# A change to a kernel

A Trainium2 kernel in Tile. Each change is traced through the code before it is run; then its result is given, and at the end why.

## The inputs

From the reference program:

~~~python
D_MODEL = 1024
BATCH = 1
SEQ = 256
DEPTH = 4
CHUNK = 64
N_MIXERS = 3
N_RET = (DEPTH + 2) // 3
N_CONV = (DEPTH + 1) // 3
N_SB = DEPTH // 3
RET_HEADS = 4
RET_DK = D_MODEL // RET_HEADS
RET_DV = 2 * D_MODEL // RET_HEADS
ROPE_BASE = 10000.0
CONV_WIDTH = 31
SB_HEADS = 16
SB_DH = D_MODEL // SB_HEADS
SB_BLOCK = 128
D_FF = 4 * D_MODEL
EPS = 1e-6
kernel_name = "hybrid_ret_conv_stickbreak_trunk"
_drawn_inputs = setup_inputs
def setup_inputs(seed: int = 0) -> dict:
    key = jax.random.key(seed)
    ks = iter(jax.random.split(key, 32))
    f32 = jnp.float32
    def nrm(shape, scale):
        return jax.random.normal(next(ks), shape, f32) * scale
    def gain(shape):
        return 1.0 + 0.02 * jax.random.normal(next(ks), shape, f32)
    D = D_MODEL
    return {
        "x": jax.random.normal(next(ks), (BATCH, SEQ, D), f32),
        "norm_mix": gain((DEPTH, D)),
        "norm_ffn": gain((DEPTH, D)),
        "ret_w_in": nrm((N_RET, D, 6 * D), D ** -0.5),
        "ret_q_norm": gain((N_RET, RET_DK)),
        "ret_k_norm": gain((N_RET, RET_DK)),
        "ret_gn_w": gain((N_RET, 2 * D)),
        "ret_gn_b": nrm((N_RET, 2 * D), 0.01),
        "ret_w_out": nrm((N_RET, 2 * D, D), (2 * D) ** -0.5),
        "conv_pw1_w": nrm((N_CONV, D, 2 * D), D ** -0.5),
        "conv_pw1_b": nrm((N_CONV, 2 * D), 0.01),
        "conv_dw_w": nrm((N_CONV, CONV_WIDTH, D), CONV_WIDTH ** -0.5),
        "conv_dw_b": nrm((N_CONV, D), 0.01),
        "conv_ln_w": gain((N_CONV, D)),
        "conv_ln_b": nrm((N_CONV, D), 0.01),
        "conv_pw2_w": nrm((N_CONV, D, D), D ** -0.5),
        "conv_pw2_b": nrm((N_CONV, D), 0.01),
        "sb_w_in": nrm((N_SB, D, 3 * D), D ** -0.5),
        "sb_q_norm": gain((N_SB, SB_DH)),
        "sb_k_norm": gain((N_SB, SB_DH)),
        "sb_w_out": nrm((N_SB, D, D), D ** -0.5),
        "ffn_w1": nrm((DEPTH, D, D_FF), D ** -0.5),
        "ffn_w2": nrm((DEPTH, D_FF, D), D_FF ** -0.5),
        "final_norm": gain((D,)),
    }
def setup_inputs(seed=0):
    import zlib
    import numpy as np
    out = dict(_drawn_inputs(seed))
    spreads = {}
    factors = {'ret_q_norm': 3.941,
     'ret_k_norm': 3.81,
     'ret_gn_w': 3.886,
     'ret_gn_b': 7.832,
     'conv_pw1_b': 8.0,
     'conv_dw_b': 5.859,
     'conv_ln_w': 5.426,
     'conv_ln_b': 8.0,
     'conv_pw2_b': 7.444,
     'sb_q_norm': 28.374,
     'sb_k_norm': 27.884,
     'final_norm': 8.431}
    for name, (base, spread) in spreads.items():
        noise = np.random.default_rng([zlib.crc32(name.encode()), seed]).standard_normal(out[name].shape)
        drawn = base * np.exp(spread * noise) if base else spread * noise
        out[name] = __import__('jax').numpy.asarray(drawn.astype(out[name].dtype))
    for name, factor in factors.items():
        out[name] = (out[name] * factor).astype(out[name].dtype)
    return out
~~~

## The kernel

This version passes the check below. Parts that the changes do not touch are left out, as marked.

~~~python
import numpy as np
from contextlib import ExitStack
import concourse.bass as bass
import concourse.tile as tile
from concourse import mybir
from concourse._compat import with_exitstack
F32 = mybir.dt.float32
F32R = mybir.dt.float32r
I32 = mybir.dt.int32
AF = mybir.ActivationFunctionType
ALU = mybir.AluOpType
AX = mybir.AxisListType
P = 128
D = 1024
S = 256
DFF = 4096
DEPTH = 4
NM = 3
RH = 4
DK = 256
DV = 512
CH = 64
CW = 31
SH = 16
DH = 64
EPS = 1e-6
DST = 6
SB_ORDER = (
    "p00 p01 r p02 p03 p10 n0 p11 p12 p13 t0 p20 n1 l0 s0 p21 w02 p22 p23 n2 w00 t1 p30 l1 p31 p32 s1"
    " w01 w12 p33 w10 t2 w11 v00 n3 l2 s2 v01 w22 v02 v03 t3 w20 v10 l3 v11 s3 w32 w21 v12 v13 w31 w30"
    " m0 m1",
    "m2 m3",
)
PET = (2, 3, 4, 5, 6, 7)
DVT = (0, 1)
NG = 8
HW = S + NG - 1
HL = S + CW
RAWW = 8 * HW
MANUAL = {mybir.EngineType.DVE, mybir.EngineType.PE, mybir.EngineType.Pool, mybir.EngineType.Activation}
NEG = -1e30
def _b_pair(name, l, c0, nkb):
    return [(name, l, "b", kb, c0) for kb in range(nkb)]
def _plan():
    u = []
    for i in range(DEPTH):
        kind, j = i % NM, i // NM
        if kind == 0:
            for h in range(RH):
                if i == h == 0:
                    u += [("ret_w_in", j, "qk", kb, 0) for kb in range(4)]
                    continue
                u += _b_pair("ret_w_in", j, h * DK, 2)
# ... lines 54 to 83 left out
PLAN = _plan()
NUNIT = len(PLAN)
UPC = 2
NCHUNK = NUNIT // UPC
# ... lines 88 to 98 left out
        o.reshape(P, nk, nc_)[...] = blk.reshape(nk, P, nc_).transpose(1, 0, 2)
    return out
def _param_cols():
    off, cols = 0, {}
    def add(key, n):
        nonlocal off
        cols[key] = off
        off += n
    add("norm_mix", DEPTH * 8)
# ... lines 108 to 114 left out
    add("pw1b", 16)
    add("dww", len(DVT) * CW)
    add("dwp", len(PET) * NG * 4)
    add("dwb", 8)
    add("lnw", 8)
# ... lines 120 to 125 left out
PCOL, NPCOL = _param_cols()
NP0 = 2 * DEPTH * 8
def _pack_params(inp):
    out = np.zeros((P, NPCOL), np.float32)
    def put(key, vec):
        v = vec.reshape(-1, P).T
        out[:, PCOL[key] : PCOL[key] + v.shape[1]] = v
    put("norm_mix", inp["norm_mix"])
    put("norm_ffn", inp["norm_ffn"])
# ... lines 135 to 141 left out
    dw = inp["conv_dw_w"][0]
    for i, t in enumerate(DVT):
        out[:, PCOL["dww"] + i * CW : PCOL["dww"] + (i + 1) * CW] = dw[:, t * P : (t + 1) * P].T
    for i, t in enumerate(PET):
        for g in range(NG):
            for s in range(4):
                if g + s:
                    v = dw[g + NG * s - 1, t * P : (t + 1) * P].reshape(4, 32).T
                    o = PCOL["dwp"] + (i * NG + g) * 4
                    out[32 * s : 32 * s + 32, o : o + 4] = v
    put("dwb", inp["conv_dw_b"][0])
# ... lines 153 to 160 left out
def _const_cols():
    off, cols = 0, {}
    for key, n in [
        ("id", P), ("neg", P), ("U", P), ("m1", P), ("sc", 4), ("o32", 32), ("id32", 32), ("sel", 4),
        ("cos", S), ("sin", S), ("D", RH * 384),
    ]:
        cols[key] = off
        off += n
    return cols, off
CCOL, NCCOL = _const_cols()
def _consts():
    out = np.zeros((P, NCCOL), np.float32)
    def put(key, a):
        out[:, CCOL[key] : CCOL[key] + a.shape[1]] = a
    r = np.arange(P)
# ... lines 176 to 180 left out
    put("id32", np.tile(np.eye(32), (4, 1)))
    put("sel", (r[:, None] // 32 == np.arange(4)[None, :]) / 32)
    put("sc", np.tile(np.array([[1 / 1024, 1 / 512, 1 / 256, 1 / 128]]), (P, 1)))
# ... lines 184 to 189 left out
    key, tok = t[:, None], t[None, :]
    same = key // CH == tok // CH
# ... lines 192 to 196 left out
    return out
def v3(ap, a, b):
    return ap.rearrange("p (a b) -> p a b", a=a, b=b)
class Trunk:
    def __init__(self, ctx, tc, xT, w, prm, cst, out):
        self.tc, self.nc = tc, tc.nc
        self.w_d, self.out_d, self.x_d = w, out, xT
        pool = lambda name, bufs, **k: ctx.enter_context(tc.tile_pool(name=name, bufs=bufs, **k))
        self.cp = pool("cp", 1)
        self.raw = pool("raw", 3)
# ... lines 207 to 212 left out
        self.prp = pool("prp", 3)
# ... lines 214 to 220 left out
        self.prm0 = self.cp.tile([P, NP0], F32, name="prm0", tag="prm0")
        self.prm = self.cp.tile([P, NPCOL - NP0], F32, name="prm", tag="prm")
        self.cst = self.cp.tile([P, NCCOL], F32, name="cst", tag="cst")
        self.rawt = self.raw.tile([P, RAWW], F32, name="raw0", tag="raw")
        self.raw1 = self.raw.tile([P, RAWW], F32, name="raw1", tag="raw")
        self.ones = self.cp.tile([P, 512], mybir.dt.bfloat16, name="ones", tag="ones")
# ... lines 227 to 229 left out
        for p in range(4):
            t = self.cp.tile([P, 512], F32, name=f"x{p}", tag=f"x{p}")
# ... lines 232 to 242 left out
    def warm(self, n):
        ps = self.mis()
        for _ in range(n):
            self.tc.keep_in_program_order(
                self.nc.tensor.matmul(ps, self.ones[:, :P], self.ones, start=True, stop=True, skip_group_check=True)
            )
    def nm(self, s):
        self.n += 1
        return f"{s}_{self.n}"
    def c(self, key, n, o=0):
        return self.cst[:, CCOL[key] + o : CCOL[key] + o + n]
    def p(self, key, o=0, n=1):
        a = PCOL[key] + o
        return self.prm0[:, a : a + n] if a < NP0 else self.prm[:, a - NP0 : a - NP0 + n]
    def sc(self, k):
        return self.c("sc", 1, {1024: 0, 512: 1, 256: 2, 128: 3}[k])
    def acc(self):
        return self.acc_p.tile([P, 512], F32, name=self.nm("acc"), tag="acc")
    def mis(self):
        return self.mis_p.tile([P, 512], F32, name=self.nm("mis"), tag="mis")
    def bigt(self, dt=F32):
        return self.big.tile([P, 512], dt, name=self.nm("big"), tag="big")
    def tmp(self, n=512, dt=F32):
        return self.t2.tile([P, 512], dt, name=self.nm("t2"), tag="t2")[:, :n]
    def col(self, n, tag):
        return self.colp.tile([P, n], F32, name=self.nm(tag), tag=tag)
    def unit(self, key):
        nc = self.nc
        assert PLAN[self.un] == key, (PLAN[self.un], key)
        o = self.un % UPC
        if o == 0 and self.un:
            self.rawt = self.raw1
            if self.un > UPC:
                self.rawt = self.raw.tile([P, RAWW], F32, name=self.nm("raw"), tag="raw")
                n = 1024 if self.un < 4 * UPC else UPC * 1024
                for o in range(0, UPC * 1024, n):
                    nc.sync.dma_start(self.rawt[:, o : o + n], self.w_d[self.un // UPC][:, o : o + n])
            i = self.un // UPC - DST
            if 0 <= i < RH:
                n = CCOL["D"] + i * 384
                self.tc.keep_in_program_order(nc.sync.dma_start(self.cst[:, n : n + 384], self.cst_d[:, n : n + 384]))
        o = self.un % UPC
        src = self.rawt[:, o * 1024 : (o + 1) * 1024]
        hi = self.wp.tile([P, 1024], F32R, name=self.nm("wh"), tag="wh")
        lo = self.wp.tile([P, 1024], F32R, name=self.nm("wl"), tag="wl")
        n = 512 if self.un < 2 * UPC else 1024
        for i in range(0, 1024, n):
            s = slice(i, i + n)
            nc.scalar.copy(hi[:, s], src[:, s])
            nc.vector.tensor_sub(lo[:, s], src[:, s], hi[:, s])
        self.un += 1
        return hi, lo
    def unit_raw(self, key, tiles):
        assert PLAN[self.un] == key, (PLAN[self.un], key)
        o = self.un % UPC * 1024
        for t in tiles:
            self.nc.sync.dma_start(t, self.w_d[self.un // UPC][:, o : o + 512])
            o += 512
        self.un += 1
        return tiles
    def table(self, name):
        self.tc.keep_in_program_order(self.nc.scalar.preload_act_table_set(name))
    def split(self, src, eng="act"):
        nc = self.nc
        o = self.bigt(F32R)
        (nc.scalar.copy if eng == "act" else nc.vector.tensor_copy)(o[:, :S], src)
        nc.vector.tensor_sub(o[:, S:], src, o[:, :S])
        return o
# ... lines 311 to 325 left out
    def colsum(self, dst, src, sc, start=True, stop=True):
        return self.nc.tensor.matmul(dst, src, sc, start=start, stop=stop, skip_group_check=True)
    def bcast(self, cols, tag, bufs=2):
        nc = self.nc
        ps = self.mis()
        for t in range(2):
            nc.tensor.matmul(
                ps[:, t * P : (t + 1) * P], cols[:, t : t + 1].to_broadcast([P, P]), self.id, start=True, stop=True
            )
        b = self.bc.tile([P, S], F32, name=self.nm(tag), tag=tag, bufs=bufs)
        nc.scalar.copy(b, ps[:, :S])
        return b
    def bcast_1(self, c, tag):
        nc = self.nc
        ps = self.mis()
        nc.tensor.matmul(ps[:, :P], c.to_broadcast([P, P]), self.id, start=True, stop=True)
        b = self.bc.tile([P, P], F32, name=self.nm(tag), tag=tag, bufs=1)
        nc.scalar.copy(b, ps[:, :P])
        return b
    def b2(self, b):
        return b.unsqueeze(1).to_broadcast([P, 2, S])
    def norm_begin(self):
        self.z = [None] * 8
        self.sq = None
    def norm_pair(self, p, wkey, wo, sq=True):
        nc = self.nc
        x = self.x[p]
        if wkey is not None:
            for j in range(2):
                s = slice(j * S, (j + 1) * S)
                wc = self.p(wkey, wo + 2 * p + j)
                z = self.zp.tile([P, 512], F32R, name=self.nm("z"), tag=f"z{2 * p + j}")
# ... lines 358 to 364 left out
    def norm_sq(self, p):
        nc = self.nc
        q = self.tmp()
        nc.scalar.activation(out=q, in_=self.x[p], func=AF.Square)
        if self.sq is None:
            self.sq = q
        else:
            a = self.tmp()
            (nc.vector if p == 3 and self.quick else nc.gpsimd).tensor_add(a, self.sq, q)
            self.sq = a
    def norm_r(self, halves=True):
        nc = self.nc
        sq, n = self.sq, 2
# ... lines 378 to 380 left out
        ps = self.mis()
# ... lines 382 to 389 left out
    def zs(self, k):
        return self.z[k]
    def mm_b(self, ps, w, acts, k0, first, last, before=None):
        nc = self.nc
        wh, wl = v3(w[0], 4, 256), v3(w[1], 4, 256)
        for kk in range(4):
            if before is not None:
                before(kk)
            a = acts(k0 + kk)
            ah, al = a[:, :S], a[:, S:]
            for m in range(2):
                o = ps[:, m * S : (m + 1) * S]
                cs = slice(m * P, (m + 1) * P)
                st = first and kk == 0 and m == 0
                en = last and kk == 3
                kw = dict(skip_group_check=True)
                nc.tensor.matmul(o, wh[:, kk, cs], ah, start=st, stop=False, **kw)
                nc.tensor.matmul(o, wh[:, kk, cs], al, start=False, stop=False, **kw)
                nc.tensor.matmul(o, wl[:, kk, cs], ah, start=False, stop=en, **kw)
    def mm_n(self, ps, w, acts, k0, first, last, ms):
        nc = self.nc
        wh, wl = v3(w[0], 4, 256), v3(w[1], 4, 256)
        kw = dict(skip_group_check=True)
        for kk in range(4):
            a = acts(k0 + kk)
            for m in ms:
                o = ps[m][:, :S]
                cs = slice(m * P, (m + 1) * P)
                nc.tensor.matmul(o, wh[:, kk, cs], a[:, :S], start=first and kk == 0, stop=False, **kw)
                nc.tensor.matmul(o, wh[:, kk, cs], a[:, S:], start=False, stop=False, **kw)
                nc.tensor.matmul(o, wl[:, kk, cs], a[:, :S], start=False, stop=last and kk == 3, **kw)
    def mm_w(self, ps, w, acts, k0, first, last):
        nc = self.nc
        wh, wl = v3(w[0], 4, 256), v3(w[1], 4, 256)
        kw = dict(skip_group_check=True)
        for kk in range(4):
            a = acts(k0 + kk)
            for m in range(2):
                cs = slice(m * P, (m + 1) * P)
                nc.tensor.matmul(ps[m], wh[:, kk, cs], a, start=first and kk == 0, stop=False, **kw)
                nc.tensor.matmul(ps[m][:, :S], wl[:, kk, cs], a[:, :S], start=False, stop=last and kk == 3, **kw)
    def pair_b(self, name, l, c0, acts, nkb=2):
        ps = self.acc()
        for kb in range(nkb):
            w = self.unit((name, l, "b", kb, c0))
            self.mm_b(ps, w, acts, kb * 4, kb == 0, kb == nkb - 1)
        return ps
    def pair_w(self, name, l, c0, acts, nkb=2):
        nc = self.nc
        ps = [self.acc(), self.acc()]
        for kb in range(nkb):
            w = self.unit((name, l, "b", kb, c0))
            self.mm_w(ps, w, acts, kb * 4, kb == 0, kb == nkb - 1)
        return self.sum_w(ps)
    def sum_w(self, ps):
        nc = self.nc
        o = self.tmp()
        for m in range(2):
            s = slice(m * S, (m + 1) * S)
            nc.scalar.copy(o[:, s], ps[m][:, S:])
            nc.vector.tensor_add(o[:, s], ps[m][:, :S], o[:, s])
        return o
    def pairs_qk(self, name, l, c0):
        nc = self.nc
        ps = [[self.acc(), self.acc()], [self.mis(), self.mis()]]
        kw = dict(skip_group_check=True)
# ... lines 456 to 467 left out
    def res_pairs(self, name, l, acts, nkb, group, evac, before=None):
        for g in range(4 // group):
            ps = [self.acc() for _ in range(group)]
            for kb in range(nkb):
                if before is not None:
                    before(kb)
                for p in range(group):
                    w = self.unit((name, l, "b", kb, (g * group + p) * 256))
                    self.mm_b(ps[p], w, acts, kb * 4, kb == 0, kb == nkb - 1)
                    if kb == nkb - 1:
                        evac(g * group + p, ps[p])
# ... lines 479 to 539 left out
    def final_sum(self, q, m):
        for t in range(2):
            self.tc.keep_in_program_order(self.colsum(
                self.fst[:, t : t + 1], q[:, m * S + t * P : m * S + (t + 1) * P], self.sc(1024), False, m == 1
            ))
    def turn(self, p, xw, js=(0, 1), ts=(1, 0)):
        nc = self.nc
        for j in js:
            for t in ts:
                c = (p % 2) * S + j * P
                self.tc.keep_in_program_order(
                    nc.tensor.transpose(self.rows[t][:, c : c + P], xw[:, j * S + t * P : j * S + (t + 1) * P], self.id)
                )
# ... lines 553 to 555 left out
        ps = [self.acc(), self.acc()]
# ... lines 557 to 600 left out
    def retention(self, j, nxt):
# ... lines 602 to 669 left out
        for h in range(RH):
# ... lines 671 to 675 left out
            for t in range(2):
# ... lines 677 to 684 left out
                else:
# ... lines 686 to 689 left out
                    vt += [vh, vl]
            v.append(vt)
            ps = self.mis()
            for e in range(2):
                s = e * S
                nc.tensor.matmul(ps[:, :S], k[h][:, s : s + P], q[h][:, s : s + S], start=e == 0, stop=e == 1)
            for e in range(2):
# ... lines 697 to 699 left out
                )
            a = self.tmp(S), self.bigt()[:, :P]
            for t, (c0, c1) in enumerate(((0, S), (S, S + P))):
                nc.vector.scalar_tensor_tensor(
                    out=a[t], in0=ps[:, c0:c1], scalar=ck[:, t * 4 + h : t * 4 + h + 1],
                    in1=self.c("D", c1 - c0, h * 384 + c0), op0=ALU.mult, op1=ALU.mult,
                )
            A.append((self.split(a[0]), a[1]))
        y = []
        for h in range(RH):
            yb = [self.mis(), self.mis()]
            for d in range(4):
                o = yb[d // 2][:, (d % 2) * S : (d % 2 + 1) * S]
                ds = slice(d * P, (d + 1) * P)
                (vh, vl, v1), (a0, a1) = v[h], A[h]
                kw = dict(skip_group_check=True)
# ... lines 716 to 720 left out
            for e in range(2):
                s = self.tmp()
                nc.scalar.activation(out=s, in_=yb[e], func=AF.Square)
                sq.append(s)
            ss = self.tmp()
            nc.gpsimd.tensor_add(ss, sq[0], sq[1])
            sh = self.tmp(S)
            nc.gpsimd.tensor_add(sh, ss[:, :S], ss[:, S:])
            vr = self.mis()
            for t in range(2):
                self.colsum(vr[:, t : t + 1], sh[:, t * P : (t + 1) * P], self.sc(512))
            m = self.col(2, "vm2")
            fh = v3(fq, 2, 4)[:, :, h]
            nc.vector.tensor_mul(m, vr[:, :2], v3(fq2, 2, 4)[:, :, h])
            nc.vector.tensor_scalar(out=m, in0=m, scalar1=EPS, scalar2=None, op0=ALU.add)
            rs = self.rsqrt(m, 2, "v")
            G = self.col(2, "G")
            nc.vector.tensor_mul(G, rs, fh)
            sg = []
            for p in range(2):
                ps = self.pair_b("ret_w_in", j, 4 * D + h * DV + p * 256, self.zs)
                t = self.tmp()
                nc.vector.tensor_mul(v3(t, 2, S), v3(ps, 2, S), self.b2(rb))
                s = self.bigt()
                nc.scalar.activation(out=s, in_=t, func=AF.Silu)
                sg.append(s)
                if p == 0:
                    Gb = self.bcast(G, "Gb")
            for e in range(2):
                u = self.tmp()
                nc.vector.tensor_mul(v3(u, 2, S), v3(yb[e], 2, S), self.b2(Gb))
                a = self.tmp()
                for f in range(2):
                    cc = h * 4 + e * 2 + f
                    s = slice(f * S, (f + 1) * S)
                    nc.scalar.activation(
                        out=a[:, s], in_=u[:, s], func=AF.Identity,
                        scale=self.p(("gw", j), cc), bias=self.p(("gb", j), cc),
                    )
                pr = self.tmp()
                nc.vector.tensor_mul(pr, a, sg[e])
                y += [self.split(pr[:, :S], "dve"), self.split(pr[:, S:], "dve")]
        self.out_proj("ret_w_out", j, y, 4, 2, nxt)
    def out_begin(self, nxt, bias=None):
        nc = self.nc
        self.norm_begin()
        def evac(p, ps):
            x = self.x[p]
            if bias is None:
                nc.vector.tensor_add(x, ps, x)
            else:
                for f in range(2):
                    s = slice(f * S, (f + 1) * S)
                    nc.vector.scalar_tensor_tensor(
                        out=x[:, s], in0=ps[:, s], scalar=self.p(bias, 2 * p + f), in1=x[:, s],
                        op0=ALU.add, op1=ALU.add,
                    )
            self.norm_pair(p, *nxt)
        return evac
    def out_proj(self, name, l, y, nkb, group, nxt, bias=None, before=None):
        self.res_pairs(name, l, lambda k: y[k], nkb, group, self.out_begin(nxt, bias), before)
    def mm_a(self, ps, w, kb):
        nc = self.nc
        wh, wl = v3(w[0], 2, 512), v3(w[1], 2, 512)
        for kk in range(2):
            k = kb * 2 + kk
            z = self.zs(k)
            zh, zl = z[:, :S], z[:, S:]
            for t in range(2):
                s = slice(t * P, (t + 1) * P)
                nc.tensor.matmul(ps[t], zh[:, s], wh[:, kk], start=k == 0, stop=False, skip_group_check=True)
                nc.tensor.matmul(ps[t], zh[:, s], wl[:, kk], start=False, stop=False, skip_group_check=True)
                nc.tensor.matmul(ps[t], zl[:, s], wh[:, kk], start=False, stop=k == 7, skip_group_check=True)
    def conv(self, j, nxt):
        nc = self.nc
        self.table("sigmoid_and_others")
        hc = []
        rb = None
        strip, h4 = {}, {}
        for i, d in enumerate(PET):
            strip[d] = []
            for b in range(NG // 4):
                o = self.bigt()
                nc.gpsimd.tensor_mul(
                    v3(o, 16, 32), self.c("id32", 32).unsqueeze(1).to_broadcast([P, 16, 32]),
                    self.p("dwp", (i * NG + b * 4) * 4, 16).unsqueeze(2).to_broadcast([P, 16, 32]),
                )
                strip[d].append(o)
        def spread(d):
            rows = self.dram.tile([2, 4, 32, HL], F32, name=self.nm("hd"), tag="hd")
            for i in range(2):
                nc.sync.dma_start(rows[i].rearrange("j c u -> (j c) u"), hc[d + i][:, :HL])
            t = self.raw.tile([P, RAWW], F32, name=self.nm("raw"), tag="raw")
            for s in range(4):
                nc.sync.dma_start(
                    v3(t[32 * s : 32 * s + 32], 8, HW),
                    rows.rearrange("i j c u -> c (i j) u")[:, :, NG * s : NG * s + HW],
                )
            for i in range(2):
                h4[d + i] = t[:, i * 4 * HW : (i + 1) * 4 * HW]
        def gate_in(p, pg):
            u, sg = self.tmp(), self.tmp()
            nc.vector.tensor_mul(v3(u, 2, S), v3(pg, 2, S), self.b2(rb))
            for f in range(2):
                s = slice(f * S, (f + 1) * S)
                nc.scalar.activation(out=sg[:, s], in_=u[:, s], func=AF.Sigmoid, bias=self.p("pw1b", 8 + 2 * p + f))
            return sg
        def glu(p, pa, sg):
            va = self.tmp()
            nc.vector.tensor_mul(v3(va, 2, S), v3(pa, 2, S), self.b2(rb))
            for f in range(2):
                s = slice(f * S, (f + 1) * S)
                o = self.bigt()
                nc.gpsimd.memset(o[:, :CW], 0.0)
                nc.vector.scalar_tensor_tensor(
                    out=o[:, CW : CW + S], in0=va[:, s], scalar=self.p("pw1b", 2 * p + f), in1=sg[:, s],
                    op0=ALU.add, op1=ALU.mult,
                )
                hc.append(o)
        with self.tc.manual_schedule(engines={mybir.EngineType.PE, mybir.EngineType.DVE}):
            w = [self.unit(("conv_pw1_w", j, "b", kb, c)) for c in (D, 0) for kb in range(2)]
            pg, pa = self.acc(), self.acc()
            self.mm_b(pg, w[0], self.zs, 0, True, False)
            self.mm_b(pg, w[1], self.zs, 4, False, True, lambda kk: self.norm_r(False) if kk == 3 else None)
            self.mm_b(pa, w[2], self.zs, 0, True, False)
            rb = self.bcast(self.r, "rb")
            sg = gate_in(0, pg)
            self.mm_b(pa, w[3], self.zs, 4, False, True)
            glu(0, pa, sg)
        for p in range(1, 4):
            pg = self.pair_b("conv_pw1_w", j, D + p * 256, self.zs)
            pa = self.pair_b("conv_pw1_w", j, p * 256, self.zs)
            if p == 3:
                spread(2)
                spread(4)
            glu(p, pa, gate_in(p, pg))
        spread(6)
        self.table("silu_and_others")
        tap = lambda t, w: hc[t][:, w + 1 : w + 1 + S]
        wc = lambda t, w: self.p("dww", DVT.index(t) * CW + w)
        db = lambda t: self.p("dwb", t)
        kw = dict(skip_group_check=True)
        cc = [self.bigt() for _ in range(8)]
        halves = lambda t: (t()[:, :S], t()[:, :S])
        r0, r1 = halves(self.mis), halves(self.bigt)
        pb, pbs = {}, [self.acc() for _ in range(4)]
        for i, d in enumerate(PET):
            pb[d] = pbs[i % 4][:, (i // 4) * S : (i // 4 + 1) * S]
        def tap_dve(t, w, a, first=False, bias=False):
            if bias:
                nc.vector.tensor_scalar(
                    out=a, in0=tap(t, w), scalar1=wc(t, w), scalar2=db(t), op0=ALU.mult, op1=ALU.add
                )
            elif first:
                nc.vector.tensor_scalar(out=a, in0=tap(t, w), scalar1=wc(t, w), scalar2=None, op0=ALU.mult)
            else:
                nc.vector.scalar_tensor_tensor(out=a, in0=tap(t, w), scalar=wc(t, w), in1=a, op0=ALU.mult, op1=ALU.add)
        def tap_pool(t, w, a, first=False, bias=False):
            pr = a if first else self.prp.tile([P, S], F32, name=self.nm("pr"), tag="pr")
            if bias:
                nc.scalar.activation(out=pr, in_=tap(t, w), func=AF.Identity, scale=wc(t, w), bias=db(t))
            else:
                nc.scalar.activation(out=pr, in_=tap(t, w), func=AF.Copy, scale=wc(t, w))
            if not first:
                nc.gpsimd.tensor_add(a, a, pr)
        def hs(h, o=0):
            return slice(o + h * P, o + (h + 1) * P)
        def taps_pe(d, h, gs=range(NG)):
            for g, j in ((g, j) for g in gs for j in range(4)):
                nc.tensor.matmul(
                    pb[d][32 * j : 32 * j + 32, hs(h)],
                    strip[d][g // 4][:, ((g % 4) * 4 + j) * 32 : ((g % 4) * 4 + j + 1) * 32],
                    h4[d][:, hs(h, j * HW + g)], start=g == 0, stop=g == NG - 1, **kw,
                )
        L = {}
        def square(d, *h):
            s = hs(h[0]) if h else slice(0, S)
            nc.scalar.activation(out=cc[d][:, S:][:, s], in_=cc[d][:, s], func=AF.Square)
        def stats(h, *ds):
            if ("st", h) not in L:
                L["st", h] = self.mis()
            for d in ds:
                o = 32 * (d % 4)
                nc.tensor.matmul(
                    L["st", h][o : o + 32, :S], self.c("o32", 32), v3(cc[d], 2, S)[:, :, hs(h)],
                    start=d < 4, stop=d + 4 > (7 if h == 0 else 6), **kw,
                )
        def stats_out(h):
            L["sm", h] = self.tmp(S)
            nc.scalar.copy(L["sm", h], L["st", h][:, :S])
            L["sc", h] = self.mis()
        def cols(h, src, sc, first=False, last=False):
            for e in range(2):
                self.colsum(L["sc", h][:, e : e + 1], src[e], self.sc(sc), first and e == 0, last)
        def cols_st(h, last):
            cols(h, [L["sm", h][:, hs(e)] for e in range(2)], 128, first=True, last=last)
        def cols_tile(h, d, last):
            cols(h, [cc[d][:, hs(h, e * S)] for e in range(2)], 1024, last=last)
        def mean_in(h):
            L["mc", h] = self.col(1, "lnc")
            nc.vector.tensor_copy(L["mc", h], L["sc", h][:, :1])
        def mean_out(h):
            L["mb", h] = self.bcast_1(L["mc", h], f"lnb{h}")
        def scale_in(h):
            mc, m2, m = L["mc", h], self.col(1, "lnm2"), self.col(1, "lnm")
            nc.vector.tensor_mul(m2, mc, mc)
            nc.vector.scalar_tensor_tensor(
                out=m, in0=L["sc", h][:, 1:2], scalar=EPS, in1=m2, op0=ALU.add, op1=ALU.subtract
            )
            L["rs", h] = self.rsqrt(m, 1, "v")
        def scale_out(h):
            L["rb", h] = self.bcast_1(L["rs", h], f"lnr{h}")
        def sum_1():
            nc.gpsimd.tensor_add(cc[1][:, :S], r1[0], r1[1])
        def shift_a():
            L["ps"] = self.mis()
            for t in range(2):
                self.colsum(L["ps"][:, t : t + 1], cc[1][:, t * P : (t + 1) * P], self.sc(128))
        def shift_b():
            s0 = self.col(2, "lns")
            nc.vector.tensor_copy(s0, L["ps"][:, :2])
            L["s"] = self.bcast(s0, "Gb")
        def shift_c():
            nc.gpsimd.tensor_sub(cc[1][:, :S], cc[1][:, :S], L["s"])
        def fin(d, a, b):
            c = cc[d][:, :S]
            nc.vector.tensor_sub(c, a, L["s"])
            nc.vector.tensor_add(c, c, b)
        def fin_pe(h, *ds):
            for d in ds:
                nc.vector.scalar_tensor_tensor(
                    out=cc[d][:, hs(h)], in0=pb[d][:, hs(h)], scalar=db(d), in1=L["s"][:, hs(h)],
                    op0=ALU.add, op1=ALU.subtract,
                )
                square(d, h)
        y = {}
        def swish_mean(h, *ds):
            for d in ds:
                c = cc[d][:, hs(h)]
                nc.vector.tensor_sub(c, c, L["mb", h])
        def swish(h, *ds):
            def begin(d):
                c = cc[d][:, hs(h)]
                nc.vector.tensor_mul(c, c, L["rb", h])
                ak = dict(in_=c, func=AF.Silu, scale=self.p("lnw", d), bias=self.p("lnb", d))
                if d >= 4:
                    if d not in y:
                        y[d] = self.bigt(F32R)
                    nc.scalar.activation(out=y[d][:, hs(h)], **ak)
                nc.scalar.activation(out=c, **ak)
            def end(d):
                if d >= 4:
                    nc.vector.tensor_sub(y[d][:, hs(h, S)], cc[d][:, hs(h)], y[d][:, hs(h)])
            begin(ds[0])
            for d, e in zip(ds, ds[1:] + (None,)):
                if e is not None:
                    begin(e)
                end(d)
        def mm_h(p, kks, h):
            for kk in kks:
                w = v3(W[p][kk // 2], 2, 256)
                for m in range(2):
                    nc.tensor.matmul(
                        ps[p][:, m * S : (m + 1) * S][:, hs(h)], w[:, kk % 2, m * P : (m + 1) * P], cc[kk][:, hs(h)],
                        start=kk == m == h == 0, stop=False, **kw,
                    )
        key = lambda kb, p: ("conv_pw2_w", j, "b", kb, p * 256)
        with self.tc.manual_schedule(engines=MANUAL):
            for w in range(CW):
                tap_pool(1, w, r1[w % 2], w < 2, w == 0)
                tap_dve(0, w, r0[w % 2], w < 2, w == 0)
            sum_1()
            W = [self.unit_raw(key(0, p), [(self.tmp if p < 2 else self.bigt)() for _ in range(2)]) for p in range(4)]
            taps_pe(2, 0)
            shift_a()
            taps_pe(3, 0)
            shift_b()
            shift_c()
            square(1)
            taps_pe(4, 0)
            fin_pe(0, 2, 3, 4)
            fin(0, *r0)
            square(0)
            taps_pe(5, 0)
            fin_pe(0, 5)
            taps_pe(6, 0)
            fin_pe(0, 6)
            stats(0, 0, 1, 2, 3)
            taps_pe(7, 0)
            fin_pe(0, 7)
            taps_pe(2, 1)
            stats(0, 4, 5, 6, 7)
            stats_out(0)
            taps_pe(3, 1, range(4))
            cols_st(0, True)
            mean_in(0)
            taps_pe(3, 1, range(4, NG))
            mean_out(0)
            scale_in(0)
            swish_mean(0, 0, 1, 2, 3)
            taps_pe(4, 1)
            scale_out(0)
            fin_pe(1, 2, 3)
            taps_pe(5, 1)
            swish(0, 0, 1, 2, 3)
            fin_pe(1, 4)
            stats(1, 0, 1, 2, 3)
            taps_pe(6, 1)
            fin_pe(1, 5)
            swish_mean(0, 4, 5, 6, 7)
            fin_pe(1, 6)
            taps_pe(7, 1, range(4))
            stats(1, 4, 5, 6)
            stats_out(1)
            taps_pe(7, 1, range(4, NG))
            fin_pe(1, 7)
            ps = [self.acc() for _ in range(4)]
            mm_h(0, range(2), 0)
            cols_st(1, False)
            mm_h(0, range(2, 3), 0)
            cols_tile(1, 7, True)
            mean_in(1)
            mm_h(0, range(3, 4), 0)
            mm_h(1, range(2), 0)
            mean_out(1)
            scale_in(1)
            swish_mean(1, 0, 1, 2, 3)
            mm_h(1, range(2, 4), 0)
            mm_h(2, range(3), 0)
            scale_out(1)
            mm_h(2, range(3, 4), 0)
            mm_h(3, range(4), 0)
            swish(1, 0, 1, 2, 3)
            for p in range(4):
                mm_h(p, range(4), 1)
            swish_mean(1, 4, 5, 6, 7)
            swish(0, 4, 5, 6, 7)
            swish(1, 4, 5, 6, 7)
        evac = self.out_begin(nxt, "pw2b")
        for p in range(4):
            self.mm_b(ps[p], self.unit(key(1, p)), lambda k: y[k], 4, False, True)
            evac(p, ps[p])
    def stick(self, j, nxt):
        nc = self.nc
        self.table("natural_log_exp_and_others")
        kw = dict(skip_group_check=True)
        Ur, m1r, idr, negr = (self.cp.tile([P, P], F32R, name=f"{k}r", tag=f"{k}r") for k in ("U", "m1", "id", "neg"))
        for t, key in ((Ur, "U"), (m1r, "m1"), (idr, "id"), (negr, "neg")):
            nc.vector.tensor_copy(t, self.c(key, P))
        G = {}
        def proj(b, kb):
            if kb == 0:
                G["p", b] = self.acc(), self.acc()
            w = self.unit(("sb_w_in", j, "qk", kb, b * 256))
            self.mm_a(G["p", b], w, kb)
        def rnorm():
            self.norm_r(False)
            G["r64"], G["rr"] = self.col(2, "r64"), self.col(4, "rr")
            nc.vector.tensor_scalar(out=G["r64"], in0=self.r2, scalar1=1.0 / DH, scalar2=None, op0=ALU.mult)
            rr = v3(G["rr"], 2, 2)
            nc.vector.tensor_scalar(out=rr[:, :, 0], in0=self.r, scalar1=DH ** -0.5, scalar2=None, op0=ALU.mult)
            nc.vector.tensor_copy(rr[:, :, 1], self.r)
        def norm(b):
            pss = G["p", b]
            m = self.col(16, "qkm")
            for t in range(2):
                sq = self.tmp()
                nc.scalar.activation(out=sq, in_=pss[t], func=AF.Square)
                ss = self.col(8, f"sbs{t}")
                nc.vector.tensor_reduce(out=ss, in_=v3(sq, 8, DH), op=ALU.add, axis=AX.X)
                nc.vector.tensor_scalar(
                    out=m[:, t * 8 : t * 8 + 8], in0=ss, scalar1=G["r64"][:, t : t + 1], scalar2=EPS,
                    op0=ALU.mult, op1=ALU.add,
                )
            rs = self.rsqrt(m, 16, "qk")
            f = self.col(16, "sbf")
            nc.vector.tensor_mul(v3(f, 4, 4), v3(rs, 4, 4), G["rr"].unsqueeze(2).to_broadcast([P, 4, 4]))
            for t in range(2):
                sc = self.tmp()
                nc.vector.tensor_mul(
                    v3(sc, 8, DH), v3(pss[t], 8, DH), f[:, t * 8 : t * 8 + 8].unsqueeze(2).to_broadcast([P, 8, DH])
                )
                G["sc", b, t] = sc
        def trans(b):
            for isk in range(2):
                pt = self.mis()
                for pr in range(2):
                    for t in range(2):
                        nc.tensor.transpose(
                            pt[:, pr * S + t * P : pr * S + (t + 1) * P],
                            G["sc", b, t][:, isk * S + pr * P : isk * S + (pr + 1) * P], self.id,
                        )
                if isk:
                    G["k", b] = self.bigt()
                    nc.scalar.activation(out=G["k", b], in_=pt, func=AF.Copy, scale=self.p("sk"))
                else:
                    G["q", b] = self.bigt(), self.bigt()
                    for e, g in enumerate(("sqe", "sqo")):
                        nc.scalar.activation(out=G["q", b][e], in_=pt, func=AF.Copy, scale=self.p(g))
        def logits(b):
            z2, z0, z1 = self.mis(), self.mis(), self.mis()
            zb = G["z", b] = [z0, z1, z2]
            kT, qT = G["k", b], G["q", b]
            for h in range(4):
                pr, e = divmod(h, 2)
                nc.tensor.matmul(
                    zb[2][:, h * P : (h + 1) * P], kT[:, pr * S + P : (pr + 1) * S],
                    qT[e][:, pr * S + P : (pr + 1) * S], start=h == 0, stop=False, **kw,
                )
            nc.tensor.matmul(v3(zb[2], 4, P), idr, negr.unsqueeze(1).to_broadcast([P, 4, P]), start=False, stop=True, **kw)
            for pr in range(2):
                for e in range(2):
                    nc.tensor.matmul(
                        zb[pr][:, e * S : (e + 1) * S], kT[:, pr * S : pr * S + P],
                        qT[e][:, pr * S : (pr + 1) * S], start=e == 0, stop=False, **kw,
                    )
                nc.tensor.matmul(
                    v3(zb[pr], 2, S)[:, :, :P], idr, negr.unsqueeze(1).to_broadcast([P, 2, P]),
                    start=False, stop=True, **kw,
                )
        def soft(b):
            zb = G["z", b]
            for i in (2, 0, 1):
                ab, ex, ln, l = self.tmp(), self.tmp(), self.tmp(), self.tmp()
                nc.scalar.activation(out=ab, in_=zb[i], func=AF.Abs)
                nc.scalar.activation(out=ex, in_=ab, func=AF.Exp, scale=-1.0)
                nc.scalar.activation(out=ln, in_=ex, func=AF.Ln, bias=1.0)
                nc.vector.scalar_tensor_tensor(out=l, in0=zb[i], scalar=0.0, in1=ln, op0=ALU.max, op1=ALU.add)
                lh, ll = self.bigt(F32R), self.bigt(F32R)
                nc.vector.tensor_copy(lh, l)
                nc.vector.tensor_sub(ll, l, lh)
                G["l", b, i] = lh, ll
        def weights(b, i):
            zb = G["z", b]
            for x in G["l", b, i]:
                nc.tensor.matmul(zb[i], Ur, x, start=False, stop=True, **kw)
            if i < 2:
                o = v3(zb[i], 2, S)[:, :, P:]
                for x in G["l", b, 2]:
                    nc.tensor.matmul(o, m1r, v3(x[:, i * S : (i + 1) * S], 2, P), start=False, stop=True, **kw)
            G["A", b, i] = self.bigt()
            nc.scalar.activation(out=G["A", b, i], in_=zb[i], func=AF.Exp)
        def values(cb, kb):
            if kb == 0:
                G["pv", cb] = self.acc(), self.acc()
            pv = G["pv", cb]
            w = self.unit(("sb_w_in", j, "a", kb, 2 * D + cb * 512))
            self.mm_a(pv, w, kb)
            if kb == 3:
                for t in range(2):
                    G["v", cb, t] = self.bigt()
                    nc.scalar.activation(out=G["v", cb, t], in_=pv[t], func=AF.Copy, scale=self.r[:, t : t + 1])
        def mix(b):
            A = [G["A", b, i] for i in range(3)]
            yb = self.mis()
            for h in range(4):
                pr, e = divmod(h, 2)
                hd = b * 4 + h
                vs = slice((hd % 8) * DH, (hd % 8 + 1) * DH)
                o = yb[e * DH : (e + 1) * DH, pr * S : (pr + 1) * S]
                nc.tensor.matmul(
                    o, G["v", hd // 8, 0][:, vs], A[pr][:, e * S : (e + 1) * S], start=True, stop=False, **kw
# ... lines 1183 to 1191 left out
        def go(steps):
            for step in steps.split():
                table[step[0]](*(int(c) for c in step[1:]))
        def between(kb):
            if kb == 1:
                go(SB_ORDER[1])
# ... lines 1198 to 1200 left out
    def run(self):
        self.epsc = self.cp.tile([P, 1], F32, name="epsc", tag="epsc")
# ... lines 1203 to 1214 left out
@with_exitstack
def trunk_kernel(ctx: ExitStack, tc: tile.TileContext, *args):
    Trunk(ctx, tc, *args).run()
def kernel(**inputs):
# ... lines 1219 to 1229 left out
    args = [
        nc.dram_tensor(n, a.shape, mybir.dt.from_np(a.dtype), kind="ExternalInput").ap() for n, a in arrays.items()
    ]
    args.append(nc.dram_tensor("out_0", (S, D), F32, kind="ExternalOutput").ap())
# ... lines 1234 to 1239 left out
~~~

## The check

Each version is built for the chip and then run in the instruction-level simulator with its race detector on. The run must end, and the outputs must be finite and agree with the reference within bounds. A version can fail by a data race, a semaphore race, a deadlock, NaN or inf, wrong values, a read of memory that it has not written, or a refusal by the build. The simulator fills memory that was never written with NaN and refuses most reads of bytes that still belong to an earlier tile. Tile gives a tile its slot at its first write; tiles of one tag take their slots in the order in which the code first writes them, while other ready work may be reordered; a deadlock over slots is found when the kernel is built.

## Change 1, to the kernel above

~~~diff
--- before.py
+++ after.py
@@ -31,8 +31,8 @@
     " m0 m1",
     "m2 m3",
 )
-PET = (2, 3, 4, 5, 6, 7)
-DVT = (0, 1)
+PET = (2, 3, 4, 5, 6)
+DVT = (0, 1, 7)
 NG = 8
 HW = S + NG - 1
 HL = S + CW
@@ -806,17 +806,17 @@
                     self.p("dwp", (i * NG + b * 4) * 4, 16).unsqueeze(2).to_broadcast([P, 16, 32]),
                 )
                 strip[d].append(o)
-        def spread(d):
+        def spread(d, n=2):
             rows = self.dram.tile([2, 4, 32, HL], F32, name=self.nm("hd"), tag="hd")
-            for i in range(2):
+            for i in range(n):
                 nc.sync.dma_start(rows[i].rearrange("j c u -> (j c) u"), hc[d + i][:, :HL])
             t = self.raw.tile([P, RAWW], F32, name=self.nm("raw"), tag="raw")
             for s in range(4):
                 nc.sync.dma_start(
-                    v3(t[32 * s : 32 * s + 32], 8, HW),
-                    rows.rearrange("i j c u -> c (i j) u")[:, :, NG * s : NG * s + HW],
-                )
-            for i in range(2):
+                    v3(t[32 * s : 32 * s + 32, : n * 4 * HW], n * 4, HW),
+                    rows[:n].rearrange("i j c u -> c (i j) u")[:, :, NG * s : NG * s + HW],
+                )
+            for i in range(n):
                 h4[d + i] = t[:, i * 4 * HW : (i + 1) * 4 * HW]
         def gate_in(p, pg):
             u, sg = self.tmp(), self.tmp()
@@ -854,37 +854,38 @@
                 spread(2)
                 spread(4)
             glu(p, pa, gate_in(p, pg))
-        spread(6)
+        spread(6, 1)
         self.table("silu_and_others")
-        tap = lambda t, w: hc[t][:, w + 1 : w + 1 + S]
+        def hs(h, o=0):
+            return slice(o + h * P, o + (h + 1) * P)
+        tap = lambda t, w, h=None: hc[t][:, w + 1 : w + 1 + S] if h is None else hc[t][:, hs(h, w + 1)]
         wc = lambda t, w: self.p("dww", DVT.index(t) * CW + w)
         db = lambda t: self.p("dwb", t)
         kw = dict(skip_group_check=True)
         cc = [self.bigt() for _ in range(8)]
         halves = lambda t: (t()[:, :S], t()[:, :S])
         r0, r1 = halves(self.mis), halves(self.bigt)
+        r7 = [tuple(r[:, :P] for r in halves(t)) for t in (self.mis, self.bigt)]
         pb, pbs = {}, [self.acc() for _ in range(4)]
         for i, d in enumerate(PET):
             pb[d] = pbs[i % 4][:, (i // 4) * S : (i // 4 + 1) * S]
-        def tap_dve(t, w, a, first=False, bias=False):
+        def tap_dve(t, w, a, first=False, bias=False, h=None):
             if bias:
                 nc.vector.tensor_scalar(
-                    out=a, in0=tap(t, w), scalar1=wc(t, w), scalar2=db(t), op0=ALU.mult, op1=ALU.add
+                    out=a, in0=tap(t, w, h), scalar1=wc(t, w), scalar2=db(t), op0=ALU.mult, op1=ALU.add
                 )
             elif first:
-                nc.vector.tensor_scalar(out=a, in0=tap(t, w), scalar1=wc(t, w), scalar2=None, op0=ALU.mult)
+                nc.vector.tensor_scalar(out=a, in0=tap(t, w, h), scalar1=wc(t, w), scalar2=None, op0=ALU.mult)
             else:
-                nc.vector.scalar_tensor_tensor(out=a, in0=tap(t, w), scalar=wc(t, w), in1=a, op0=ALU.mult, op1=ALU.add)
-        def tap_pool(t, w, a, first=False, bias=False):
-            pr = a if first else self.prp.tile([P, S], F32, name=self.nm("pr"), tag="pr")
+                nc.vector.scalar_tensor_tensor(out=a, in0=tap(t, w, h), scalar=wc(t, w), in1=a, op0=ALU.mult, op1=ALU.add)
+        def tap_pool(t, w, a, first=False, bias=False, h=None):
+            pr = a if first else self.prp.tile([P, S], F32, name=self.nm("pr"), tag="pr")[:, : a.shape[1]]
             if bias:
-                nc.scalar.activation(out=pr, in_=tap(t, w), func=AF.Identity, scale=wc(t, w), bias=db(t))
+                nc.scalar.activation(out=pr, in_=tap(t, w, h), func=AF.Identity, scale=wc(t, w), bias=db(t))
             else:
-                nc.scalar.activation(out=pr, in_=tap(t, w), func=AF.Copy, scale=wc(t, w))
+                nc.scalar.activation(out=pr, in_=tap(t, w, h), func=AF.Copy, scale=wc(t, w))
             if not first:
                 nc.gpsimd.tensor_add(a, a, pr)
-        def hs(h, o=0):
-            return slice(o + h * P, o + (h + 1) * P)
         def taps_pe(d, h, gs=range(NG)):
             for g, j in ((g, j) for g in gs for j in range(4)):
                 nc.tensor.matmul(
@@ -903,7 +904,7 @@
                 o = 32 * (d % 4)
                 nc.tensor.matmul(
                     L["st", h][o : o + 32, :S], self.c("o32", 32), v3(cc[d], 2, S)[:, :, hs(h)],
-                    start=d < 4, stop=d + 4 > (7 if h == 0 else 6), **kw,
+                    start=d < 4, stop=d >= 4 or h == 1 and d == 2, **kw,
                 )
         def stats_out(h):
             L["sm", h] = self.tmp(S)
@@ -937,15 +938,29 @@
             for t in range(2):
                 self.colsum(L["ps"][:, t : t + 1], cc[1][:, t * P : (t + 1) * P], self.sc(128))
         def shift_b():
-            s0 = self.col(2, "lns")
-            nc.vector.tensor_copy(s0, L["ps"][:, :2])
-            L["s"] = self.bcast(s0, "Gb")
+            L["s0"] = self.col(2, "lns")
+            nc.vector.tensor_copy(L["s0"], L["ps"][:, :2])
+        def shift_bb():
+            L["s"] = self.bcast(L["s0"], "Gb")
         def shift_c():
             nc.gpsimd.tensor_sub(cc[1][:, :S], cc[1][:, :S], L["s"])
         def fin(d, a, b):
             c = cc[d][:, :S]
             nc.vector.tensor_sub(c, a, L["s"])
             nc.vector.tensor_add(c, c, b)
+        def taps_7(ws):
+            for w in ws:
+                tap_pool(7, w, r7[1][w % 2], w < 2, w == 0, 1)
+                tap_dve(7, w, r7[0][w % 2], w < 2, w == 0, 0)
+        def fin_7(h):
+            c, s = cc[7][:, hs(h)], L["s"][:, hs(h)]
+            if h:
+                nc.gpsimd.tensor_add(c, *r7[1])
+                nc.gpsimd.tensor_sub(c, c, s)
+            else:
+                nc.vector.tensor_sub(c, r7[0][0], s)
+                nc.vector.tensor_add(c, c, r7[0][1])
+            square(7, h)
         def fin_pe(h, *ds):
             for d in ds:
                 nc.vector.scalar_tensor_tensor(
@@ -993,72 +1008,82 @@
             W = [self.unit_raw(key(0, p), [(self.tmp if p < 2 else self.bigt)() for _ in range(2)]) for p in range(4)]
             taps_pe(2, 0)
             shift_a()
+            taps_7(range(4))
+            shift_b()
             taps_pe(3, 0)
-            shift_b()
+            shift_bb()
+            taps_7(range(4, 12))
+            taps_pe(4, 0)
             shift_c()
-            square(1)
-            taps_pe(4, 0)
             fin_pe(0, 2, 3, 4)
             fin(0, *r0)
             square(0)
+            square(1)
+            taps_7(range(12, 20))
             taps_pe(5, 0)
             fin_pe(0, 5)
+            taps_7(range(20, 28))
             taps_pe(6, 0)
+            stats(0, 0, 1, 2, 3)
             fin_pe(0, 6)
-            stats(0, 0, 1, 2, 3)
-            taps_pe(7, 0)
-            fin_pe(0, 7)
+            taps_7(range(28, CW))
+            fin_7(0)
             taps_pe(2, 1)
+            taps_pe(3, 1, range(4))
             stats(0, 4, 5, 6, 7)
             stats_out(0)
-            taps_pe(3, 1, range(4))
+            fin_pe(1, 2)
+            taps_pe(3, 1, range(4, NG))
             cols_st(0, True)
             mean_in(0)
-            taps_pe(3, 1, range(4, NG))
+            taps_pe(4, 1, range(4))
             mean_out(0)
             scale_in(0)
             swish_mean(0, 0, 1, 2, 3)
-            taps_pe(4, 1)
+            fin_pe(1, 3)
+            fin_7(1)
+            taps_pe(4, 1, range(4, NG))
+            taps_pe(5, 1, range(4))
             scale_out(0)
-            fin_pe(1, 2, 3)
-            taps_pe(5, 1)
+            fin_pe(1, 4)
+            taps_pe(5, 1, range(4, NG))
             swish(0, 0, 1, 2, 3)
-            fin_pe(1, 4)
+            fin_pe(1, 5)
             stats(1, 0, 1, 2, 3)
-            taps_pe(6, 1)
-            fin_pe(1, 5)
+            taps_pe(6, 1, range(4))
+            stats(1, 4, 5, 7)
+            stats_out(1)
             swish_mean(0, 4, 5, 6, 7)
+            swish(0, 4, 5)
+            taps_pe(6, 1, range(4, NG))
             fin_pe(1, 6)
-            taps_pe(7, 1, range(4))
-            stats(1, 4, 5, 6)
-            stats_out(1)
-            taps_pe(7, 1, range(4, NG))
-            fin_pe(1, 7)
             ps = [self.acc() for _ in range(4)]
             mm_h(0, range(2), 0)
             cols_st(1, False)
             mm_h(0, range(2, 3), 0)
-            cols_tile(1, 7, True)
+            cols_tile(1, 6, True)
             mean_in(1)
             mm_h(0, range(3, 4), 0)
             mm_h(1, range(2), 0)
             mean_out(1)
             scale_in(1)
+            W1 = [self.unit(key(1, 0))]
             swish_mean(1, 0, 1, 2, 3)
+            swish(0, 6, 7)
             mm_h(1, range(2, 4), 0)
             mm_h(2, range(3), 0)
             scale_out(1)
             mm_h(2, range(3, 4), 0)
             mm_h(3, range(4), 0)
             swish(1, 0, 1, 2, 3)
+            W1.append(self.unit(key(1, 1)))
             for p in range(4):
                 mm_h(p, range(4), 1)
             swish_mean(1, 4, 5, 6, 7)
-            swish(0, 4, 5, 6, 7)
             swish(1, 4, 5, 6, 7)
         evac = self.out_begin(nxt, "pw2b")
         for p in range(4):
-            self.mm_b(ps[p], self.unit(key(1, p)), lambda k: y[k], 4, False, True)
+            self.mm_b(ps[p], W1.pop(0) if W1 else self.unit(key(1, p)), lambda k: y[k], 4, False, True)
             evac(p, ps[p])
     def stick(self, j, nxt):
         nc = self.nc
~~~

### Trace

1. The diff, hunk by hunk.
 - `PET` loses 7 and `DVT` gains 7: parameter columns and loop sets change.
 - `spread(d, n=2)`: a DRAM tile `hd`, a `raw` slot and `h4`, now for n tiles; the last call is `spread(6, 1)`.
 - `hs` moves up, and `tap`, `tap_dve` and `tap_pool` gain `h`. `prp` tiles are sliced to the width of `a`.
 - `r7`: two `mis` tiles and two `big` tiles.
 - `stats`: new stop flags.
 - `shift_b` is split into `shift_b` (copy out of `L["ps"]`) and `shift_bb` (broadcast through a `mis` tile).
 - `taps_7` and `fin_7` are new.
 - The manual sequence is rewritten: tile 7 goes to DVE (half 0) and ACT/Pool (half 1), the stats of half 1 take 4, 5, 7, and `cols_tile(1, 6, True)` supplies the rest.
 - `W1` pulls two `unit` calls into the manual block, and the closing loop pops them.

2. Parameter columns. `add("dww", len(DVT) * CW)` gives 3·31 = 93 columns, and `add("dwp", len(PET) * NG * 4)` gives 5·32 = 160. The packing loops enumerate the same tuples. `wc(7, w)` reads `DVT.index(7) * CW + w` = 62 + w, which packing fills from `dw[:, 896:1024].T` at i = 2. Strip offsets `(i * NG + b * 4) * 4` end at i = 4, b = 1: 144 + 16 = 160. The ranges agree.

3. `spread(6, 1)`. HW = 263, HL = 287, RAWW = 2104. With n = 1 the destination is `t[32s:32s+32, :1052]` as 4 × 263, and the source is `rows[:1]` as c × 4 × u, sliced from 8s to 8s + 263. At s = 3 that ends at 287 = HL. Only `rows[0]` is written and only `rows[:1]` is read. `h4[6]` is columns 0..1051; the largest read for d = 6 starts at 3·263 + 7 + 128 = 924 and ends at 1052. Nothing unwritten is read. `hc[6]` exists, since glu(3) precedes the call.

4. Tap windows. `hc[7][:, hs(h, w+1)]` at h = 1, w = 30 spans 159..287, inside the CW + S = 287 columns written. At h = 0, w = 0 it spans 1..129. `pr` narrows to 128 columns, matching `a`. The bigt-based accumulators for half 1 are in SBUF, which Pool may access. The `mis`-based ones are touched by DVE only. Engine legality holds.

5. Is the number of live `mis` tiles affordable? First, how many slots can that tag have? `mis` and `acc` both hand out `[P, 512]` F32, 2 KiB per partition, exactly one bank, and matmuls write both. The Trainium skill's PSUM page gives 8 banks per partition. `pbs = [self.acc() for _ in range(4)]` holds four `acc` tiles: `pb[2]`, `pb[3]`, `pb[4]`, `pb[5]` lie in pbs 0, 1, 2, 3. All four get half 0 (`taps_pe(2,0)` to `taps_pe(5,0)`) before `taps_pe(2,1)` starts half 1 and `fin_pe(1, ...)` reads them. Four `acc` tiles are therefore live at once, so `acc` needs at least 4 slots. At most 4 banks remain for `mis`, whatever the unseen pool lines say. The old sequence fits that: r0 takes two, `L["ps"]` one, the broadcast in `shift_b` one.

6. Which `mis` tiles are live at `taps_7(range(4))`? `halves = lambda t: (t()[:, :S], t()[:, :S])` calls `t` twice, so each use makes two tiles. `r0` is two `mis` tiles, and `r7[0]` is two more. First writes in code order:
 - w = 0 of the 31-tap loop: `tap_dve(0, 0, r0[0], ...)`, slot 1.
 - w = 1: `r0[1]`, slot 2.
 - `shift_a`: `self.colsum(L["ps"][:, t : t + 1], ...)`, slot 3.
 - `taps_7`, w = 0: `tap_dve(7, 0, r7[0][0], True, True, 0)`, slot 4.
 - `taps_7`, w = 1: `tap_dve(7, 1, r7[0][1], True, False, 0)`, a fifth tile.

7. Can one of the first four be released before that fifth write?
 - `r0[0]` and `r0[1]`: last read by `fin(0, *r0)`, a DVE pair that comes after `fin_pe(0, 2, 3, 4)`, far later.
 - `r7[0][0]`: read and rewritten at w = 2, 4, ..., 30, and read by `fin_7(0)`.
 - `L["ps"]`: read by `nc.vector.tensor_copy(L["s0"], L["ps"][:, :2])` in `shift_b`. The sequence is `shift_a()`, `taps_7(range(4))`, `shift_b()`, so this copy follows w = 3 of `taps_7`.

 All of these are on DVE. Could the copy be moved ahead of the w = 1 tap? The block is `manual_schedule(engines=MANUAL)` and MANUAL includes `mybir.EngineType.DVE`, so the code's order is DVE's order. The `scalar_tensor_tensor` or `tensor_scalar` of w = 1 must come first. It needs a slot that only later DVE instructions free, so the wait closes on itself.

8. Does another order of slot grants escape? If `r7[0][1]` preceded `L["ps"]`, r0 and r7[0] would fill four slots, and `L["ps"]` would then wait on `fin(0, *r0)`, which reads `L["s"]`, which derives from `L["ps"]`: still a cycle. The demand is five in either case. Slots are given in the code's write order, so step 6's order is the one that applies. Slicing to `[:, :P]` does not help: each call is a full-bank tile, and two live tiles do not share one.

9. Would things recover after `shift_b`? `shift_bb` asks for one more `mis` tile for the broadcast while r0 and r7[0] hold four and `fin(0, *r0)` needs `L["s"]` from that broadcast. With four slots this is a second cycle of the same kind, further on.

10. Remaining places, briefly. `stats` half 0: d = 4..7 each close their quadrant with stop. Half 1: d = 2 closes quadrant 2 (no 6), and 4, 5, 7 close the others; `cols_tile(1, 6, True)` adds the missing tile. `stats(1, 4, 5, 7)` comes after `fin_7(1)` and `fin_pe(1, 5)`, and `cols_tile(1, 6, ...)` after `fin_pe(1, 6)`. `square` for 7 is called by `fin_7`, and `square(1)` follows `shift_c`. The statistics cover tiles 0..7 once in both halves.

11. `W1`. `unit(key(1, 0))` and `unit(key(1, 1))` are called after the four `unit_raw` calls and in ascending p; the later loop pops them for p = 0, 1 and makes p = 2, 3 itself. The order equals the old one, so the `PLAN` assert is unaffected. The sizes of the `wh`/`wl`, `big` and `t2` pools are in left-out lines, so their slot demand cannot be summed here. `swish(0, 6, 7)` follows `swish_mean(0, 4, 5, 6, 7)` and `scale_out(0)`, and each `y[d]` is created at its first use.

12. Weighing. The column tables, windows, DRAM bounce and statistics are sound. The slot demand for `mis` is five live tiles against at most four banks, and the only early release lies behind the blocked instruction on an engine kept in program order. It holds on every schedule and is met while building, before any simulated value could go wrong. The forecast is a deadlock over PSUM slots reported at build.

Verdict before the run: it deadlocks (chance of passing: 4 in 100).

### Result

The version deadlocked.

~~~text
DeadlockException: Deadlock detected!
Tile mis_856_4884 (needed by I-5068, InstTensorScalarPtr from kernel.py::878) is waiting for a slot of tag 'mis' of pool 'mis' (bufs=4); all of that tag's slots are held by mis_851_4879, mis_852_4880, mis_855_4883, mis_900_5062.
Tile raw_961_5626 (needed by I-5627, InstDMACopy from kernel.py::279) is waiting for a slot of tag 'raw' of pool 'raw' (bufs=3); all of that tag's slots are held by raw_833_4837, raw_835_4845, raw_842_4865.
If the tiles on a line above must be live at the same time, raise bufs= for their tag or give some of them another tag.
  line 1259, in kernel: with tile.TileContext(nc, schedule_with_timeline_sim=True) as tc:
~~~

## Trying a fix

Step 6 found it: `mis_856` is `r7[0][1]`; `mis_851` and `mis_852` are `r0`, `mis_855` is `r7[0][0]`, `mis_900` is `L["ps"]`. The `raw` line follows: three spread tiles await halted `taps_pe`. Packing each `r7` pair into one tile also cures step 9.

~~~diff
--- before.py
+++ after.py
@@ -866,5 +866,5 @@
         halves = lambda t: (t()[:, :S], t()[:, :S])
         r0, r1 = halves(self.mis), halves(self.bigt)
-        r7 = [tuple(r[:, :P] for r in halves(t)) for t in (self.mis, self.bigt)]
+        r7 = [(t[:, :P], t[:, P:S]) for t in (self.mis(), self.bigt())]
         pb, pbs = {}, [self.acc() for _ in range(4)]
         for i, d in enumerate(PET):
~~~

`r0` takes two `mis` slots, the packed pair one and `L["ps"]` the fourth. The copy in `shift_b` frees that fourth slot for the broadcast of `shift_bb`. The `big` demand drops by one tile. Both packed accumulators in PSUM are touched by DVE alone, at disjoint columns. The `raw` tiles go free once PE advances. The remaining risk is a fault in the new order that the deadlock hid, or a pool size in a left-out line. Chance of passing: 86 in 100.

The patched version passed the check.

The run confirms that three long-lived `mis` tiles leave a slot for `L["ps"]` and then for the broadcast of `shift_bb`. The patch cures the fault and keeps the change's schedule; on the `mis` side it gives up no overlap between engines, since only DVE touches that pair. Packing the `big` pair was not tested alone, so its need is not proven. The patched version was not run on a chip.

## Why change 1 failed

The rule is that tiles live at once under one tag must fit its `bufs`: when all the slots are held, at least one of them must be able to come free without the waiting instruction. Here every release stands behind that instruction on an engine kept in code order. The limit of four is in the message, and the order comes from `manual_schedule(engines=MANUAL)`. Before the change `halves(self.mis)` served only `r0`, so with `L["ps"]` or the broadcast at most three `mis` tiles were live at that point.

On a chip. The build stops while the instructions are being ordered, so no program exists and nothing reaches a chip.

The trace in hindsight. The forecast was right, by the cause the message gives. Steps 6 and 7 decided it, and both hold: first writes counted in order, then the only early release, `L["ps"]`, shown to lie behind the blocked DVE tap.

Step 5 inferred at most four `mis` banks from eight banks and four live `acc` tiles; the message confirms `bufs=4`. Step 9's further cycle at `shift_bb` was never reached by the failing build; the patched version passes that point with `r7[0]` in one tile.

Step 11 left the `wh`/`wl`, `big` and `t2` demand open because the pool lines are left out. The patched version passes with the same `W1` and `swish` placement, but it uses one fewer `big` tile, so it does not show whether the failing version's `big` demand would have fitted.

To carry over. When a change adds long-lived tiles to a tag, count the tile calls inside helper lambdas and list the tiles live at each first write in a manually ordered block. Where all slots are held, check that at least one release does not stand behind the waiting instruction, by its engine's order or by its data.
